# A change to a kernel

A Trainium2 kernel in Tile. Each change is traced through the code before it is run; then its result is given, and at the end why.

## The inputs

From the reference program:

~~~python
D_MODEL = 1024
BATCH = 1
SEQ = 512
DEPTH = 2
DA_HEADS = 4
DA_QK_DIM = 64
DA_V_DIM = 2 * DA_QK_DIM
DA_ROT_DIM = DA_QK_DIM // 4
ROPE_THETA = 500000.0
Q_BLOCK = 128
RET_HEADS = 4
RET_QK_DIM = 32
RET_V_DIM = 2 * RET_QK_DIM
RET_THETA = 10000.0
RET_CHUNK = 128
POOL_GROUPS = 4
POOL_DIM = 64
POOL_WINDOWS = (2, 4, 8, 16)
DA_WIDTH = DA_HEADS * DA_V_DIM
RET_WIDTH = RET_HEADS * RET_V_DIM
POOL_WIDTH = POOL_GROUPS * POOL_DIM
MIX_WIDTH = DA_WIDTH + RET_WIDTH + POOL_WIDTH
SPLIT_SIZES = (DA_HEADS * 2 * DA_QK_DIM, DA_HEADS * 2 * DA_QK_DIM, DA_WIDTH,
               RET_HEADS * RET_QK_DIM, RET_HEADS * RET_QK_DIM, RET_WIDTH, RET_WIDTH,
               POOL_WIDTH)
IN_WIDTH = 2560
D_FF = 2816
CONV_WIDTH = 3
EPS = 1e-6
N_META = 16
GRID_W = 64
GLA_HEADS = 4
GLA_DK = 64
GLA_DV = 128
GLA_KEY = GLA_HEADS * GLA_DK
GLA_VAL = GLA_HEADS * GLA_DV
GLA_RANK = 16
GLA_TAU = 16.0
CHUNK = 64
ATT_HEADS = 8
ATT_KV_HEADS = 2
HEAD_DIM = 64
ATT_Q = ATT_HEADS * HEAD_DIM
def setup_inputs(seed=0):
    out = dict(first_inputs(seed))
    for name, value in second_inputs(seed + 1).items():
        if name != "x":
            out[name + "_2"] = value
    return out
def setup_inputs(seed=0):
    import zlib
    import numpy as np
    out = dict(_drawn_inputs(seed))
    spreads = {}
    factors = {'meta_tokens_2': 3.312,
     'norm_gains_2': 4.562,
     'gla_b2_2': 5.688,
     'gla_gn_2': 8.0,
     'q_norm_2': 8.0,
     'k_norm_2': 8.0,
     'b_merge_2': 8.0,
     'final_norm_2': 2.731}
    for name, (base, spread) in spreads.items():
        noise = np.random.default_rng([zlib.crc32(name.encode()), seed]).standard_normal(out[name].shape)
        drawn = base * np.exp(spread * noise) if base else spread * noise
        out[name] = __import__('jax').numpy.asarray(drawn.astype(out[name].dtype))
    for name, factor in factors.items():
        out[name] = (out[name] * factor).astype(out[name].dtype)
    return out
~~~

## The kernel

This version passes the check below. Parts that the changes do not touch are left out, as marked.

~~~python
import math
from contextlib import ExitStack
import numpy as np
import concourse.bacc as bacc
import concourse.bass as bass
import concourse.tile as tile
from concourse import mybir
from concourse._compat import with_exitstack
from concourse.bass_utils import run_bass_kernel_spmd
F32 = mybir.dt.float32
F32R = mybir.dt.float32r
BF16 = mybir.dt.bfloat16
I32 = mybir.dt.int32
AF = mybir.ActivationFunctionType
ALU = mybir.AluOpType
AX = mybir.AxisListType
PSUM = bass.MemoryType.PSUM
D = 1024
NX = 512
NMETA = 16
T2 = NX + NMETA
NK = 8
DFF = 2816
NF = DFF // 128
L = 2
EPS = 1e-6
LAM_INIT = [0.8 - 0.6 * math.exp(-0.3 * l) for l in range(L)]
# ... lines 28 to 30 left out
SW16 = [(i + 16) % 32 for i in range(32)]
NSLOT = 63
FA = (1.5, 0.8), (1.5, 0.8)
FQ = 4.0, 4.0
LAG = 2
PO = ()
PR = 0
NO = 2
NR = 5
FRL = 1.5
FRN = 2.0
VG = 3
RG = 9
FG = (2.5, 1.0)
FR = 0.0
WB = {1024: {"raw": 3, "whi": 5, "wlo": 5}, 512: {"raw": 6, "sum": 4, "whi": 8, "wlo": 8}}
LEAD = 6
USES = {"p1": ("a",), "p2": ("b",), "p6": ("s2",), "p5": ("s1",), "p7": ("s3",), "p4": ("d",), "p3": ("s4",), "g": "ab", "u": "cd"}
ROUNDS = (8, 16, NF)
DIRECT = (0, 1), (3,)
ORD = "f A0 B0 C1 D1 f E2 F2 G3"
VQ = 1
UO = ((0, 1, 2, 3),) * 3 + ((3, 2, 1, 0),)
FD = (1.3, 1.3, 1.3, 1.3, 1.3, 1.3)
MID = 4
class Net:
    def __init__(self, ctx, tc, d):
        nc = self.nc = tc.nc
        self.tc = tc
        self.d = d
        self.n = 0
        self.xp = ctx.enter_context(tc.tile_pool(name="xp", bufs=1))
        self.cp = ctx.enter_context(tc.tile_pool(name="cp", bufs=1))
        self.sp = ctx.enter_context(tc.tile_pool(name="sp", bufs=NSLOT))
        self.mp = ctx.enter_context(tc.tile_pool(name="mp", bufs=24))
        self.qp = ctx.enter_context(tc.tile_pool(name="qp", bufs=8))
# ... lines 67 to 72 left out
        self.got = {}
        self.forms = None
        self.early = 3
        self.pinned = False
        self.last = {}
        self.cst = self.cp.tile([128, 144], F32, name="cst")
        self.v2 = self.cp.tile([128, 2 * V2 + 8], F32, name="v2")
        self.v1 = self.slot("v1")
        self.xt = [self.xp.tile([128, T2], F32, name=f"xt{k}") for k in range(NK)]
        nc.scalar.dma_start(self.v1[:, : 2 * V1], d["vec1"])
        nc.gpsimd.dma_start(self.cst, d["cst"])
        nc.scalar.dma_start(self.v2, d["vec2"])
        self.pre = []
# ... lines 86 to 89 left out
    def begin(self, srcs, T, g):
# ... lines 91 to 94 left out
        for k in range(0, NK, 2):
            for i, ((raw, _, _), s) in enumerate(zip(ws, srcs)):
                o = 128 * k % self.wu
                nc.sync.dma_start(raw[128 * k // self.wu][:, o : o + 256], s[:, 128 * k : 128 * k + 256])
                if i == 0:
                    nc.sync.dma_start(self.xt[k][:, :NX], self.d["x"][k])
            nc.sync.dma_start(self.xt[k + 1][:, :NX], self.d["x"][k + 1])
        for k in range(NK):
            nc.gpsimd.dma_start(self.xt[k][:, NX:T2], self.d["meta"][k])
# ... lines 104 to 116 left out
    def nm(self, s):
        self.n += 1
        return f"{s}_{self.n}"
    def slot(self, name, dt=F32):
        return self.sp.tile([128, T2], dt, tag="s", name=self.nm(name))
    def small(self, name, dt=F32):
        return self.mp.tile([128, 32], dt, tag="m", name=self.nm(name))
    def sq128(self, name):
        return self.qp.tile([128, 128], F32, tag="q", name=self.nm(name))
    def units(self, n):
        if n != self.wu:
            self.wstack.close()
            self.wu = n
            self.wp = self.wstack.enter_context(self.tc.tile_pool(name=f"wp{self.nm('u')}", bufs=1))
    def psum(self, block):
        if block == self.block:
            return
        self.pstack.close()
        self.block = block
        mk = lambda n, b: self.pstack.enter_context(self.tc.tile_pool(name=n, bufs=b, space=PSUM))
        if block == 1:
            self.psF, self.psA = mk("psF", 2), mk("psA", 4)
        else:
            self.psP = mk("psP", 3)
        self.psS = mk(f"psS{block}", 2)
    def P(self, name):
        return self.psP.tile([128, 2, 512], F32, tag="P", name=self.nm(name))
    def S(self, name):
        return self.psS.tile([128, 512], F32, tag="S", name=self.nm(name))
    def F(self, name):
        return self.psF.tile([128, 512], F32, tag="F", name=self.nm(name))
    def A(self, name):
        return self.psA.tile([128, 512], F32, tag="A", name=self.nm(name))
    @staticmethod
    def flat(p):
        return p.rearrange("p a b -> p (a b)")[:, 256 : 256 + T2]
    def fill(self, us):
        while us > 0:
            c = next(self.filler, None)
            if c is None:
                return
            us -= c
    def need(self, *keys):
        for k in keys:
            while k not in self.got:
                if next(self.filler, None) is None and k not in self.got:
                    raise KeyError(k)
        r = [self.got.pop(k) for k in keys]
        return r if len(r) > 1 else r[0]
    def drain(self):
        for _ in self.filler:
            pass
    def table(self, f, r):
        self.nc.scalar.activation(self.small("tab")[:1, :1], r[:1, :1], f, scale=0.0)
    def wload(self, src):
        if self.pre:
            return self.pre.pop(0)
        w = []
        for c in range(0, src.shape[-1], self.wu):
            n = min(self.wu, src.shape[-1] - c)
            raw, hi, lo = (self.wtile(t) for t in ("raw", "whi", "wlo"))
            self.nc.sync.dma_start(raw[:, :n], src[:, c : c + n])
            self.wsplit(raw, hi, lo, slice(0, n))
            w.append((hi, lo))
        return tuple(zip(*w))
    def wtiles(self):
        return tuple([self.wtile(t) for _ in range(1024 // self.wu)] for t in ("raw", "whi", "wlo"))
    def wtile(self, n):
        dt = F32 if n in ("raw", "sum") else F32R
        return self.wp.tile([128, self.wu], dt, tag=n, name=self.nm(n), bufs=WB[self.wu][n])
    def wcol(self, w, c, n):
        u, o = c // self.wu, c % self.wu
        return w[u][:, o : o + n]
    def wsplit(self, raw, hi, lo, c):
        h = self.nc.scalar.activation(hi[:, c], raw[:, c], AF.Copy)
        l = self.nc.vector.tensor_tensor(out=lo[:, c], in0=raw[:, c], in1=hi[:, c], op=ALU.subtract)
        return h, l
    def split(self, a, name):
        nc = self.nc
        T = a.shape[-1]
        h = self.slot(name + "h", F32R)
        l = self.slot(name + "l", F32R)
        nc.scalar.activation(h[:, :T], a, AF.Copy)
        nc.vector.tensor_tensor(out=l[:, :T], in0=a, in1=h[:, :T], op=ALU.subtract)
        return h, l
    def mm(self, *a, **k):
        i = self.nc.tensor.matmul(*a, **k)
        if self.pinned:
            self.tc.keep_in_program_order(i)
    def queue(self, key, i):
        if key in self.last:
            self.tc.add_manual_dep(
                i.ins, self.last[key], mybir.DependencyInfo(mybir.DependencyClass.NoSync, mybir.DependencyReason.DATA),
                reason="queue",
            )
        self.last[key] = i.ins.name
    def mm3(self, ps, w, wc, xs, T, first, last, M=128, halves=(0, 1)):
        wh, wl = w
        xh, xl = xs
        whole = T == NX and len(halves) == 2
        for i, (a, b) in enumerate(((wh, xh), (wh, xl), (wl, xh))):
            st, sp = first and i == 0, last and i == 2
# ... lines 219 to 229 left out
    def outs(self, n, T, name="g", tag=None):
        if self.block == 1:
            ps = [(tag or self.A)(name) for _ in range(n)]
            return [(p, p) for p in ps]
        ps = [self.P(name) for _ in range(n)]
        return [(p[:, 0, :], p[:, 0, :]) if T == NX else (p, self.flat(p)) for p in ps]
    def group(self, srcs, xs, T, ps, halves=((0, 1),), r=None):
        ws = [self.wload(c) for c in srcs]
        rb = None
        for hv in halves:
            for k in range(NK):
                for w, o in zip(ws, ps):
                    self.mm3(o[0], w, k * 128, xs[k], T, k == 0, k == NK - 1, halves=hv)
                if r is not None and hv is halves[-1] and k == MID:
                    rb = self.stats2(r, T)
        return rb
    def job(self, key, srcs, xs, T, evac, M=128):
        us = (6 * 0.113 if T == T2 else 3 * 0.216)
        res = []
        for i, src in enumerate(srcs):
            w = self.wload(src)
            p = self.outs(1, T, tag=self.block == 1 and self.F)[0]
            for k in range(NK):
                self.mm3(p[0], w, k * M, xs[k], T, k == 0, k == NK - 1, M)
                yield us
            res.append(evac(i, p[1]))
        self.got[key] = res[0] if len(res) == 1 else res
    def xsplit(self, k, g, c=slice(0, NX), dst=None):
        if g is None:
            return None
        nc = self.nc
        x = self.xt[k][:, c]
        h, l = dst or (self.slot("xh", F32R), self.slot("xl", F32R))
        nc.scalar.activation(h[:, c], x, AF.Copy, scale=g)
        nc.vector.scalar_tensor_tensor(out=l[:, c], in0=x, scalar=g, in1=h[:, c], op0=ALU.mult, op1=ALU.subtract)
        return h, l
    def sumsq(self, k, src, c):
        nc = self.nc
        if k == 0:
            if c.start == 0:
                self.acc = self.slot("acc")
            nc.scalar.activation(self.acc[:, c], src, AF.Square)
        else:
            sq = self.slot("sq")
            nc.scalar.activation(sq[:, c], src, AF.Square)
            nc.vector.tensor_tensor(out=self.acc[:, c], in0=self.acc[:, c], in1=sq[:, c], op=ALU.add)
    def finish(self, k, T, g):
        c = slice(0, T)
        r = self.xsplit(k, g(k), c)
        self.sumsq(k, self.xt[k][:, c], c)
        if self.forms is not None and NK // 2 <= k < NK // 2 + self.early:
            self.form(k - NK // 2, T, g)
        return r
    def form(self, k, T, g):
        nc = self.nc
        a, b = slice(0, T // 2), slice(T // 2, T)
        x1, x2 = self.xt[k], self.xt[k + NK // 2]
        g1, g2 = g(k), g(k + NK // 2)
        t, u, v = self.slot("tt"), self.slot("tu"), self.slot("tv")
        stt = lambda o, i, s, j: nc.vector.scalar_tensor_tensor(
            out=o, in0=i, scalar=s, in1=j, op0=ALU.mult, op1=ALU.subtract
        )
        nc.scalar.activation(t[:, a], x1[:, a], AF.Copy, scale=g1)
        stt(u[:, a], x1[:, b], g1, t[:, a])
        stt(v[:, a], x2[:, b], g2, u[:, a])
        nc.vector.tensor_tensor(out=u[:, b], in0=v[:, a], in1=t[:, a], op=ALU.subtract)
        stt(v[:, b], x2[:, a], g2, v[:, a])
        self.forms.append((self.split(u[:, :T], "fu"), self.split(v[:, :T], "fv")))
    def compact(self, sq, blocks, col, ps, off=0, stride=1):
        nc = self.nc
        w = col.shape[-1]
        for b in blocks:
            n = 128 if b < 4 else NMETA
            c = off + b * stride
            nc.tensor.matmul(ps[:n, c : c + w], lhsT=sq[:, b * 128 : b * 128 + n], rhs=col, start=True, stop=True)
    def rsqrt(self, ps, blocks, w, f=None, scale=None):
        nc = self.nc
        meta = 4 in blocks
        a0, n = w * blocks[0], w * (blocks[-1] + 1)
        m0 = 4 * w
        t = self.small("rs_t")
        if meta:
            nc.gpsimd.memset(t[:, m0:n], 1.0)
        parts = [(128, blocks[0], min(blocks[-1] + 1, 4))] + ([(NMETA, 4, 5)] if meta else [])
        for p, b0, b1 in parts:
            o, i = t[:p, w * b0 : w * b1], ps[:p, w * b0 : w * b1]
            if f is not None:
                ft = f[:p, b0:b1].unsqueeze(2).to_broadcast([p, b1 - b0, w])
                o3, i3 = (v.rearrange("p (b w) -> p b w", w=w) for v in (o, i))
                nc.vector.tensor_tensor(out=o3, in0=i3, in1=ft, op=ALU.mult)
                i = o
            if scale is None:
                nc.vector.tensor_scalar(out=o, in0=i, scalar1=EPS, scalar2=None, op0=ALU.add)
            else:
                nc.vector.tensor_scalar(out=o, in0=i, scalar1=scale, scalar2=EPS, op0=ALU.mult, op1=ALU.add)
        ty = self.small("rs_y")
        t, y, a, b = t[:, a0:n], ty[:, a0:n], self.small("rs_a")[:, a0:n], self.small("rs_b")[:, a0:n]
# ... lines 327 to 329 left out
        nc.vector.tensor_scalar(
            out=y.bitcast(I32), in0=a.bitcast(I32), scalar1=-1, scalar2=0x5F3759DF, op0=ALU.mult, op1=ALU.add
        )
        nc.vector.tensor_tensor(out=a, in0=y, in1=y, op=ALU.mult)
        nc.vector.tensor_tensor(out=a, in0=a, in1=t, op=ALU.mult)
        nc.vector.scalar_tensor_tensor(out=b, in0=a, scalar=-10.0 / 3, in1=a, op0=ALU.add, op1=ALU.mult)
        nc.vector.scalar_tensor_tensor(out=y, in0=b, scalar=5.0, in1=y, op0=ALU.add, op1=ALU.mult)
        nc.vector.scalar_tensor_tensor(out=a, in0=y, scalar=-0.5 * 0.375**3, in1=y, op0=ALU.mult, op1=ALU.mult)
        nc.vector.tensor_tensor(out=a, in0=a, in1=t, op=ALU.mult)
        i = nc.vector.scalar_tensor_tensor(out=y, in0=a, scalar=1.5 * 0.375, in1=y, op0=ALU.add, op1=ALU.mult)
        self.chain = i.ins.name
        return ty
# ... lines 342 to 354 left out
    def bc_ps(self, T):
        return self.S("bc") if T == NX else self.flat(self.P("bc"))
    def stats(self, T):
        ps = self.S("ssq")
        bl = range(4 if T == NX else 5)
        self.compact(self.acc, bl, self.c1024, ps)
        return self.rsqrt(ps, bl, 1)
    def stats2(self, r, T):
        rb = self.slot("rbc")
        for bl in (range(4),) if T == NX else (range(4), (4,)):
            bc = self.S("bc")
            t0 = 128 * bl[0]
            n = min(T - t0, NX)
            self.bcast(r, bl, bc, base=t0)
            self.nc.scalar.copy(rb[:, t0 : t0 + n], bc[:, :n])
        return rb
    def mul_r(self, ps, rb, name):
        T = ps.shape[-1]
        t = self.slot(name)
        self.nc.vector.tensor_tensor(out=t[:, :T], in0=ps, in1=rb[:, :T], op=ALU.mult)
        return t
    def rope(self, t, C, Sn, mask, T, name, pool=None):
        nc = self.nc
        s = self.slot(name + "s")
        nc.vector.stream_shuffle(out=s[:, :T], in_=t[:, :T], mask=mask)
        o = self.slot(name)
        (pool or nc.vector).tensor_tensor(out=o[:, :T], in0=t[:, :T], in1=C[:, :T], op=ALU.mult)
        nc.vector.tensor_tensor(out=s[:, :T], in0=s[:, :T], in1=Sn[:, :T], op=ALU.mult)
        nc.vector.tensor_tensor(out=o[:, :T], in0=o[:, :T], in1=s[:, :T], op=ALU.add)
        return o
    def load(self, name, src, n):
        t = self.slot(name)
        self.nc.gpsimd.dma_start(t[: src.shape[0], :n], src)
        return t
    def c1(self, l, off):
        return lambda k: self.v1[:, l * V1 + off + k : l * V1 + off + k + 1]
    def evac_y(self, m, ps, c, gcol, y=None):
        nc = self.nc
        y = y or self.slot("y")
        self.sumsq(m, ps, c)
        nc.scalar.activation(y[:, c], ps, AF.Copy, scale=gcol(m))
        return y
    def out1(self, srcs, ks, ins, ys, gcol, next_g, tn):
# ... lines 398 to 401 left out
        H = (slice(0, 256), slice(256, NX))
# ... lines 403 to 434 left out
    def mixer1(self, l, xs):
        nc, d = self.nc, self.d
        wi = d["w_in"]
        T = NX
        B4 = range(4)
        V = slice(0, NX)
# ... lines 441 to 482 left out
        def job_u1():
            w = self.wload(wi[l, 5])
            p = self.A("u1")
            for k in range(NK):
                self.mm3(p, w, k * 128, xs[k], T, k == 0, k == NK - 1)
                yield 0.65
            self.got["u1"] = p
        def evac_g(i, p):
            g = self.mul_r(p, rb, "gr")
            nc.scalar.activation(g[:, V], g[:, V], AF.Silu)
            return g
# ... lines 494 to 511 left out
        PE_ = lambda m: nc.gpsimd if m in PO else nc.vector
# ... lines 513 to 533 left out
        def jobs():
            yield from job_u1()
            yield from job_vr()
            for h in range(5):
                if h == VG:
                    yield from self.job("g", [wi[l, 2], wi[l, 3]], xs, T, evac_g)
                if h == VQ:
                    yield from job_vda()
                if h == 4:
                    break
                yield from self.job(("qk", h), [wi[l, 6 + 2 * h], wi[l, 7 + 2 * h]], xs, T, evac_qk)
# ... lines 545 to 572 left out
        def pool_out(i, pl):
            py = self.S("py")
            nc.tensor.matmul(py, lhsT=pw[:, 128 * i : 128 * i + 128], rhs=pl[:, V], start=True, stop=True)
            yp = self.slot("yp")
            nc.scalar.activation(yp[:, V], py, AF.Copy, scale=self.c1(l, 35)(i))
            return self.split(yp[:, V], "op")
# ... lines 579 to 644 left out
        def ret_gate():
            gs = self.need("g")
            for i, os in enumerate(o_ret):
                nc.vector.tensor_tensor(out=os[:, V], in0=os[:, V], in1=gs[i][:, V], op=ALU.mult)
                o_ret[i] = mixl[4 + i] = self.split(os[:, V], "ore")
        mbf = self.cp.tile([128, 128], BF16, name=self.nm("mbf"), tag="mbf")
        ibf = self.cp.tile([128, 128], BF16, name=self.nm("ibf"), tag="ibf")
# ... lines 652 to 674 left out
        worder = [6, 7, 4, 5, 0, 1, 2, 3]
        def s1(h, i):
            if i == UO[h][0]:
                qk[h] = self.need(("qk", h))
# ... lines 679 to 693 left out
        def sB(h, i, st, scs):
# ... lines 695 to 712 left out
            return p[0]
        def s2(h, i, p):
            n = 128 * (i + 1)
            tr = self.S("dtr")
            for j in range(i + 1):
                nc.tensor.transpose(tr[:, 128 * j : 128 * j + 128], p[:, 128 * j : 128 * j + 128], self.ident)
            return tr
        def sD(h, i, tr):
            n = 128 * (i + 1)
            at = self.slot("dat")
            nc.scalar.copy(at[:, :n], tr[:, :n])
            return at
        od = {}
        def s3(h, i, at):
            if i == UO[h][0]:
                od[h] = self.S("od"), self.small("dss")
            o, ss = od[h]
            c = slice(128 * i, 128 * i + 128)
            for j in range(i + 1):
                nc.tensor.matmul(
                    o[:, c], lhsT=at[:, 128 * j : 128 * j + 128], rhs=vda[j][:, 128 * h : 128 * h + 128],
                    start=j == 0, stop=j == i,
                )
        def s4(h, i):
            o, ss = od[h]
            sq = self.sq128("dsq")
# ... lines 739 to 752 left out
        def fin2(os):
            tr = self.S("dto")
            for b in B4:
                c = slice(128 * b, 128 * b + 128)
                nc.tensor.transpose(tr[:, c], os[:, c], self.ident)
            h, l = self.slot("odh", F32R), self.slot("odl", F32R)
            g = nlam[:, 1:2]
            nc.scalar.activation(h[:, V], tr, AF.Copy, scale=g)
            nc.vector.scalar_tensor_tensor(
                out=l[:, V], in0=tr, scalar=g, in1=h[:, V], op0=ALU.mult, op1=ALU.subtract
            )
            o_da.append((h, l))
        mixl = {6: o_pool[0], 7: o_pool[1]}
        wouts = {}
        def wo_group(ms, tag):
            p = self.outs(len(ms), T, "wo", tag)
            w = [self.wload(d["w_out"][l, m]) for m in ms]
            wouts[ms] = (p, w)
            for n, k in enumerate(worder[:7]):
                while len(o_da) <= k if k < 4 else k not in mixl:
                    yield 1e9
                src = o_da[k] if k < 4 else mixl[k]
                for j in range(len(ms)):
                    self.mm3(p[j][0], w[j], 128 * k, src, T, n == 0, False)
                    yield 0.65
        def tail_jobs(t):
            yield from t
            yield from wo_group((0, 1), self.F)
        self.filler = tail_jobs(self.filler)
        q4 = []
        N = 16
# ... lines 784 to 816 left out
        for _ in wo_group((2, 3), self.A):
# ... lines 818 to 835 left out
    def mlp1(self, l, xs, next_g, tn):
        nc, d = self.nc, self.d
        V = slice(0, NX)
# ... lines 839 to 842 left out
        def conv(m):
            cs = []
            for c, u in zip((m, m + NF), pend[m]):
                o = self.slot("cc")
                nc.scalar.activation(o[:, V], u[:, 16:T2], AF.Identity, scale=w2(c), bias=cb(c))
                for s, w in ((15, w1), (14, w0)):
                    nc.vector.scalar_tensor_tensor(
                        out=o[:, V], in0=u[:, s : s + NX], scalar=w(c), in1=o[:, V], op0=ALU.mult, op1=ALU.add
                    )
                cs.append(o)
            nc.scalar.activation(cs[0][:, V], cs[0][:, V], AF.Gelu_apprx_tanh)
            nc.vector.tensor_tensor(out=cs[1][:, V], in0=cs[0][:, V], in1=cs[1][:, V], op=ALU.mult)
            acts.append(self.split(cs[1][:, V], "ca"))
        self.psum(1)
        for m in range(NF):
            if m == 0:
                p4 = self.outs(4, NX, "up")
                p2 = self.outs(2, NX, "up", self.F)
                r = self.stats(NX)
                src = [up[l, i // 2 + NF * (i % 2)] for i in range(6)]
                self.group(src[:4], xs, NX, p4, halves=((0,), (1,)))
                self.group(src[4:5], xs, NX, p2[:1])
                rb = self.group(src[5:], xs, NX, p2[1:], r=r)
            if m < 3:
                ps = (p4 + p2)[2 * m : 2 * m + 2]
            else:
                ps = self.outs(2, NX, "up")
# ... lines 870 to 872 left out
            for p in ps:
                u = self.slot("cu")
                nc.gpsimd.memset(u[:, 14:16], 0.0)
                nc.vector.tensor_tensor(out=u[:, 16:T2], in0=p[1], in1=rb[:, V], op=ALU.mult)
                us.append(u)
# ... lines 878 to 883 left out
        gcol = self.c1(l, 24)
        srcs = lambda m: d["w_down"][l, m]
        for m in range(NK - 1):
            p = self.outs(1, NX, "dn")[0]
            self.down(srcs(m), acts, NX, p)
            ys.append(self.evac_y(m, p[1], V, gcol))
        return self.out1(
            [[srcs(NK - 1)]], [(0, 128 * k, k) for k in range(NF)], acts, ys, gcol, next_g, tn
        )
    def down(self, src, acts, T, p):
        n = len(acts)
        for k in range(n):
            if 128 * k % self.wu == 0:
                w = self.wload(src[:, 128 * k : min(128 * k + self.wu, 128 * n)])
            self.mm3(p[0], w, 128 * k % self.wu, acts[k], T, k == 0, k == n - 1)
    def c2(self, l, off):
        return lambda k: self.v2[:, l * V2 + off + k : l * V2 + off + k + 1]
    def parts_of(self, gsrc, usrc):
        nc = self.nc
        t = {}
        def get(n):
            if n in t:
                return t[n]
            if n in "abcd":
                h = slice(512 * (n in "bd"), 512 * (n in "bd") + 512)
                t[n] = self.wtile("raw")
                self.queue("raw", nc.sync.dma_start(t[n], (gsrc if n in "ab" else usrc)[:, h]))
            else:
                i, j = {"s1": "cd", "s2": ("s1", "a"), "s3": "ac", "s4": ("b", "s2")}[n]
                i, j = get(i), get(j)
                t[n] = self.wtile("sum")
                op = ALU.add if n == "s1" else ALU.subtract
                self.queue("sum", nc.vector.tensor_tensor(out=t[n], in0=i, in1=j, op=op))
            return t[n]
        def parts(n):
            h, l = self.wtile("whi"), self.wtile("wlo")
            ih, il = self.wsplit(get(n), h, l, slice(0, 512))
            self.queue("whi", ih)
            self.queue("wlo", il)
            return h, l
        return parts
    def prod(self, o, w, xs, c, first):
        for k in range(NK // 2):
            l = slice(128 * k, 128 * k + 128)
            for i, (a, b) in enumerate(((0, 0), (0, 1), (1, 0))):
                self.mm(
                    o, lhsT=w[a][:, l], rhs=xs[k][b][:, c], start=first and k == 0 and i == 0,
                    stop=k == NK // 2 - 1 and i == 2, skip_group_check=not first,
                )
    def whole(self, i, xs, T, rb, act):
        ps = {}
        def one(o):
            def go(w, kd):
                p = self.outs(1, T, "gu")[0]
                w = tuple(zip(*w))
                for k in range(NK):
                    self.mm3(p[0], w, k * 128, xs[k], T, k == 0, k == NK - 1)
                ps[o] = self.mul_r(p[1], rb, "fg") if o == "g" else p[1]
                if o == "u":
                    act(i, ps["g"], ps["u"], False)
            return go
        return {"g": one("g"), "u": one("u")}
    def strassen(self, i, xs, T, rb, act):
        nc = self.nc
        h = T // 2
        a, b = slice(0, h), slice(h, T)
        x1, x2 = xs[: NK // 2], xs[NK // 2 :]
        f1, f2 = zip(*self.forms)
        s, u = self.slot("fg"), self.slot("fu")
        tt = lambda o, i, j, op: nc.vector.tensor_tensor(out=o, in0=i, in1=j, op=op)
        bank = lambda kd, n: self.P(n)[:, 0, :h] if kd == "P" else self.S(n)[:, :h]
        ps = {}
        def p1(w, kd):
            Y = ps["Y"] = bank(kd, "y")
            self.prod(Y, w[0], x1, a, True)
            nc.scalar.copy(s[:, a], Y)
        def p2(w, kd):
            X = bank(kd, "x")
            self.prod(X, w[0], x2, a, True)
            tt(s[:, a], X, s[:, a], ALU.add)
        def p6(w, kd):
            self.prod(ps["Y"], w[0], f2, a, False)
            nc.scalar.copy(s[:, b], ps["Y"])
        def p5(w, kd):
            Z = ps["Z"] = bank(kd, "z")
            self.prod(Z, w[0], f1, a, True)
        def p7(w, kd):
            self.prod(ps["Y"], w[0], f1, b, False)
            nc.scalar.copy(u[:, b], ps["Y"])
            tt(u[:, b], ps["Z"], u[:, b], ALU.add)
        def p4(w, kd):
            self.prod(ps["Y"], w[0], f2, b, False)
            nc.scalar.copy(u[:, a], ps["Y"])
        def p3(w, kd):
            self.prod(ps["Z"], w[0], x2, b, False)
            tt(s[:, b], ps["Z"], s[:, b], ALU.add)
            act(i, s, u[:, :T], True)
        return {"p1": p1, "p2": p2, "p6": p6, "p5": p5, "p7": p7, "p4": p4, "p3": p3}
    @staticmethod
    def product_order(kinds):
        LAT = 24
        need = {"p6": ("p1",), "p5": ("p1",), "p7": ("p6", "p5"), "p4": ("p7",), "p3": ("p7",), "p2": ("p1",)}
        takes = {"p1": "PS", "p5": "SP", "p2": "SP", "g": "P", "u": "P"}
        frees = {"p4": "p1", "p3": "p5", "p2": "p2", "g": "g", "u": "u"}
        left = [(m, o) for m, kd in enumerate(kinds) for o in (("p1", "p2", "p6", "p5", "p7", "p4", "p3") if kd == "7" else ("g", "u"))]
        end, out, t = {}, [], 0
        pool, has = {"P": [0] * 3, "S": [0] * 2}, {}
        inf = 10**9
        while left:
            first = left[0][0]
            best = None
            for m, o in left:
                if m > first + 1:
                    break
                if any((m, d) not in end for d in need.get(o, ())):
                    continue
                at = max([t] + [end[m, d] + (0 if (d, o) in (("p1", "p2"), ("p1", "p5"), ("p5", "p7")) else LAT) for d in need.get(o, ())])
                kd = None
                if o in takes:
                    at, _, kd = min((max(at, min(pool[q])), j, q) for j, q in enumerate(takes[o]))
                    if at >= inf:
                        continue
                if best is None or at < best[0]:
                    best = (at, m, o, kd)
            at, m, o, kd = best
            t = at + (48 if o in ("g", "u") else 12)
            end[m, o] = t
            left.remove((m, o))
            if kd:
                j = pool[kd].index(min(pool[kd]))
                pool[kd][j] = inf
                has[m, o] = kd, j
            if o in frees:
                q, j = has[m, frees[o]]
                pool[q][j] = t + LAT
            out.append((m, o, kd))
        return out
    def ffn2(self, l, f, xs, g, next_g, out=None):
        nc, d = self.nc, self.d
        T = NX if (l, f) == (L - 1, 1) else T2
# ... lines 1024 to 1030 left out
        if (l, f) == (0, 0):
            r = self.stats(T)
            for n in (3,) + (1,) * (NR - 3):
                ps = self.outs(n, T, "gu")
                o = len(done)
                last = o + n == NR
                hv = ((0,), (1,)) if n > 1 else ((0, 1),)
                rb = self.group(srcs[o : o + n], xs, T, ps, halves=hv, r=r if last else None)
                for p in ps:
                    if last:
                        done.append(self.mul_r(p[1], rb, "fg")[:, :T])
                        continue
                    t = self.slot("gur")
                    nc.scalar.copy(t[:, :T], p[1])
                    done.append(t[:, :T])
                for _ in range(2 * (n > 1) + (n == 1 and not last)):
                    self.form(len(self.forms), T, g)
        def act(i, s, u, scale):
            if scale:
                nc.vector.tensor_tensor(out=s[:, :T], in0=s[:, :T], in1=rb[:, :T], op=ALU.mult)
            nc.scalar.activation(s[:, :T], s[:, :T], AF.Silu)
            nc.vector.tensor_tensor(out=s[:, :T], in0=s[:, :T], in1=u, op=ALU.mult)
            acts[i] = self.split(s[:, :T], "fa")
        new = []
        seven = lambda m: not (m in DIRECT[bool(done)] or done[2 * m : 2 * m + 2])
        def forms(n=NK // 2):
            for _ in range(min(n, NK // 2 - len(self.forms))):
                self.form(len(self.forms), T, g)
        ahead = [2 * m for m in range(2)] if not done else [4, 0, 2]
        m0 = 0
        for m1 in ROUNDS:
            ms = list(range(m0, m1))
            if ahead and not done:
                po = self.outs(3, T, "gu")
                r = self.stats(T)
                rb = self.group(srcs[:3], xs, T, po, r=r)
                done_ = [p[1] for p in po]
            for o in ahead:
                ps = (done or done_)[o : o + 2]
                if len(ps) == 1:
                    p = self.outs(1, T, "gu")
                    self.group([srcs[o + 1]], xs, T, p)
                    ps = ps + [p[0][1]]
                gt = ps[0] if o == 4 else self.mul_r(ps[0], rb, "fg")
                if not done:
                    act(o // 2, gt, ps[1], False)
                forms(1 + (o == 0) - (o == 4))
                if done:
                    act(o // 2, gt, ps[1], False)
                ms = ms[1:]
            if ahead:
                self.last["wlo"] = self.last["sum"] = self.chain
            ahead = ()
            forms()
            self.pinned = True
            get, w, do = {}, {}, {}
            order = self.product_order(["7" if seven(m) else "2" for m in ms])
            for n in range(len(order) + LEAD):
                if n < len(order):
                    i, o, _ = order[n]
                    if i not in get:
                        get[i] = self.parts_of(srcs[2 * ms[i]], srcs[2 * ms[i] + 1])
                    w[i, o] = [get[i](p) for p in USES[o]]
                if n >= LEAD:
                    i, o, kd = order[n - LEAD]
                    m = ms[i]
                    if i not in do:
                        f = self.strassen if seven(m) else self.whole
                        do[i] = f(m - m0, xs, T, rb, act)
                    do[i][o](w.pop((i, o)), kd)
            self.pinned = False
            fin = m1 == NF
            if fin:
                self.forms, self.early = self.next_forms, 2
            dsrc = lambda i: dw[i][:, 128 * m0 : 128 * m1]
            for i in range(NK - 2 if fin and out is not None else NK):
                p = self.outs(1, T, "dn")[0]
                self.down(dsrc(i), acts, T, p)
# ... lines 1109 to 1112 left out
                )
                nc.vector.tensor_tensor(out=xv, in0=t[:, :T], in1=xv, op=ALU.add)
                if fin:
                    new.append(self.finish(i, T, next_g))
            if fin and out is not None:
                self.ending(out, [self.wload(dsrc(i)) for i in (NK - 2, NK - 1)], acts, rb)
            acts.clear()
            m0 = m1
        return new
    def ending(self, out, ws, acts, rf):
        nc = self.nc
        ps = [[self.outs(1, NX, "dn")[0][0] for _ in ws], [self.outs(1, NX, "dn")[0][0], self.S("dl")]]
        n = len(acts)
        bcs = []
        for hf in range(2):
            c = slice(256 * hf, 256 * hf + 256)
            bl = (2 * hf, 2 * hf + 1)
            for m, p, w in zip((NK - 2, NK - 1), ps[hf], ws):
# ... lines 1131 to 1136 left out
                )
                nc.vector.tensor_tensor(out=xv, in0=t[:, c], in1=xv, op=ALU.add)
                self.sumsq(m, xv, c)
            pss = self.S("ssq")
            self.compact(self.acc, bl, self.c1024, pss)
            bc = self.S("bc")
            self.bcast(self.rsqrt(pss, bl, 1), bl, bc)
# ... lines 1144 to 1148 left out
    def finals(self, out, rb, c):
        nc = self.nc
        for k in range(NK):
            y = self.slot("fy")
            nc.vector.scalar_tensor_tensor(
                out=y[:, c], in0=self.xt[k][:, c], scalar=self.v2[:, 2 * V2 + k : 2 * V2 + k + 1],
                in1=rb[:, c], op0=ALU.mult, op1=ALU.mult,
            )
            (nc.sync if k % 2 else nc.scalar).dma_start(out[k][:, c], y[:, c])
    def mixer2(self, l, xs, next_g):
        nc, d = self.nc, self.d
        last = l == L - 1
        T = T2
        TO = NX if last else T2
        B5 = range(5)
        BO = range(4 if last else 5)
        self.psum(2)
        w2 = d["w_in2"]
        PERM = lambda b: (128, b * 128) if b < 4 else (NMETA, NX)
# ... lines 1168 to 1182 left out
        def to_tok(t, blocks):
            p = self.P("tt")
            for b in blocks:
                n, t0 = PERM(b)
                o = p[:, 0, t0 : t0 + 128] if b < 4 else p[:n, 1, :128]
                nc.tensor.transpose(o, t[:, t0 : t0 + n], self.ident)
            return p
        va = [self.slot("va") for _ in range(4)]
        vam = self.slot("vam")
        def evac_t(name):
            return lambda i, p: self.mul_r(p, rb, name)
        def evac_raw(i, p):
            t = self.slot("qx")
            nc.scalar.copy(t, p)
            return t
        def evac_lr(i, p):
            lr = self.slot("lr")
            nc.vector.tensor_tensor(out=lr[:32], in0=p[:32], in1=rb[:32], op=ALU.mult)
            nc.gpsimd.memset(lr[32:33, :], 1.0)
            return lr
        def put_v(h, t):
            p = to_tok(t, B5)
            for b in range(4):
                nc.scalar.copy(va[b][:, 128 * h : 128 * h + 128], p[:, 0, 128 * b : 128 * b + 128])
            nc.scalar.copy(vam[:NMETA, 128 * h : 128 * h + 128], p[:NMETA, 1, :128])
        def gate(i, m):
            g = self.need(("g", i, m))
            nc.scalar.activation(g[:, :TO], g[:, :TO], AF.Sigmoid, bias=self.c2(l, 32 + 8 * i)(m))
            return g
# ... lines 1212 to 1243 left out
        def qk_norm(t, name):
            sq = self.slot("qsq")
            nc.scalar.activation(sq, t, AF.Square)
            vs = self.S("qva")
            self.compact(sq, B5, self.hm64, vs, 0, 2)
            rv = self.rsqrt(vs, B5, 2, r2)
            for p, b0, b1 in ((128, 0, 4), (NMETA, 4, 5)):
                o = rv[:p, 2 * b0 : 2 * b1].rearrange("p (b w) -> p b w", w=2)
                nc.vector.tensor_tensor(
                    out=o, in0=o, in1=r[:p, b0:b1].unsqueeze(2).to_broadcast([p, b1 - b0, 2]), op=ALU.mult
                )
            return rv
        def q_ready(j, t):
            rv = qk_norm(t, "q")
            sc = self.small("qsc")
            nc.vector.tensor_scalar(out=sc[:, 0:8], in0=rv[:, 0:8], scalar1=0.125, scalar2=None, op0=ALU.mult)
            nc.vector.tensor_scalar(out=sc[:, 8:16], in0=rv[:, 0:8], scalar1=-0.125, scalar2=None, op0=ALU.mult)
            q = self.rope(t, qc, qs, SW16, T, "qxr")
            if not last:
                bc = self.S("bcm")
                self.bcast(rv, (4,), bc, heads=2, base=NX)
                nc.vector.tensor_tensor(out=mq32[:, 16 * j : 16 * j + 16], in0=q[:, NX:T2], in1=bc[:, :NMETA], op=ALU.mult)
            return q, sc
# ... lines 1267 to 1298 left out
        def q_stack(q):
            res = []
            for hf in range(2):
                a, o = slice(64 * hf, 64 * hf + 64), slice(64 - 64 * hf, 128 - 64 * hf)
                s = self.slot("qst", F32R)
                nc.scalar.activation(s[a], q[a], AF.Copy)
                nc.vector.tensor_tensor(out=s[o], in0=q[a], in1=s[a], op=ALU.subtract)
                res.append(s)
            return res
        def s1(sc, terms):
            for jj, kc in ((0, slice(0, 256)), (1, slice(256, T2))):
                o = sc[:, 0, 256:512] if jj == 0 else sc[:, 1, 0 : T2 - 256]
                ops = [(q, kk) for q, hf in terms for kk in kst[hf]]
                for i, (q, kk) in enumerate(ops):
                    nc.tensor.matmul(o, lhsT=q, rhs=kk[:, kc], start=i == 0, stop=i == len(ops) - 1)
        def softmax(sc, scale, nscale):
            st = self.small("st")
            f = self.flat(sc)
            nc.vector.reduce_max(out=st[:, 0:1], in_=f, axis=AX.X)
            nc.vector.tensor_scalar(out=st[:, 1:2], in0=st[:, 0:1], scalar1=nscale, scalar2=None, op0=ALU.mult)
            p = self.slot("pp")
            nc.scalar.activation(p, f, AF.Exp, scale=scale, bias=st[:, 1:2], accum_out=st[:, 2:3])
            nc.vector.reciprocal(out=st[:, 3:4], in_=st[:, 2:3])
            nc.vector.tensor_scalar_mul(p, p, st[:, 3:4])
            return sc, p
        def s2(sc, p):
            tr = self.S("ptr")
            for b in range(4):
                nc.tensor.transpose(tr[:, 128 * b : 128 * b + 128], p[:, 128 * b : 128 * b + 128], self.ident)
            trm = sc[:NMETA, 1, 384:512]
            nc.tensor.transpose(trm, p[:, NX:T2], self.ident)
            pt, ptm = self.slot("pt"), self.sq128("ptm")
            nc.scalar.copy(pt[:, :NX], tr)
            nc.scalar.copy(ptm[:NMETA, :], trm)
            return pt, ptm
        def s3(o, ptp, n=128):
            for b in range(5):
                for hf in range(2):
                    a = slice(64 * hf, 64 * hf + 64)
                    pt, ptm = ptp[hf]
                    c = slice(0, 128) if n == 128 else a
                    lh = vb[:, 128 * b + 64 * hf : 128 * b + 64 * hf + 64] if b < 4 else vbm[:NMETA, a]
                    rh = pt[:, 128 * b + c.start : 128 * b + c.stop] if b < 4 else ptm[:NMETA, c]
                    nc.tensor.matmul(o[a], lhsT=lh, rhs=rh, start=b == 0, stop=b == 4)
        o_b = []
        def evac_o(j, o):
            h, lo = self.slot("obh", F32R), self.slot("obl", F32R)
            nc.scalar.activation(h[:, :NX], o, AF.Copy)
            nc.vector.tensor_tensor(out=lo[:, :NX], in0=o, in1=h[:, :NX], op=ALU.subtract)
            o_b.append((h, lo))
# ... lines 1349 to 1351 left out
        N = len(units)
# ... lines 1353 to 1408 left out
        gt, ab = [], []
# ... lines 1410 to 1432 left out
        def v_of(b, h):
            return va[b][:, 128 * h : 128 * h + 128] if b < 4 else vam[:NMETA, 128 * h : 128 * h + 128]
        qd, kd, sm = {}, {}, {}
        seqs = [[4, 0, 1, 2, 3], [3, 2, 1, 0] if last else [3, 2, 1, 0, 4]]
        def g1(f, dr):
            ap = self.P("ga")
            af = ap.rearrange("p a b -> p (a b)")
# ... lines 1440 to 1461 left out
            return f, dr, em
        def g2(f, dr, em):
            bl = sorted(seqs[dr][:-1])
            tk, tkm = self.slot("kt"), None
# ... lines 1466 to 1515 left out
        for b in BO:
# ... lines 1517 to 1528 left out
            for dr in range(2):
                A = self.slot("A")
# ... lines 1531 to 1619 left out
    def final(self, out):
        self.finals(out, self.stats2(self.stats(NX), NX), slice(0, NX))
ALL = ("m1", 0), ("f1", 0), ("m1", 1), ("f1", 1), ("f2", 0, 0), ("m2", 0), ("f2", 0, 1), ("f2", 1, 0), ("m2", 1), ("f2", 1, 1), ("end",)
# ... lines 1623 to 1666 left out
def fcol(v):
    return np.ascontiguousarray(np.asarray(v).reshape(-1, 128).T)
def chunks(w):
    *b, K, M = w.shape
    nb = len(b)
    w = w.reshape(*b, K // 128, 128, M // 128, 128)
    w = w.transpose(*range(nb), nb + 2, nb + 1, nb, nb + 3)
    return np.ascontiguousarray(w.reshape(*b, M // 128, 128, K))
def constants():
# ... lines 1676 to 1688 left out
    def table(rot, width, theta, reps):
        inv = f(theta) ** (-np.arange(0, rot, 2, dtype=f) / f(rot))
        ang = (pos[:, None] * inv[None, :].astype(f)).astype(f)
        cs, sn = np.cos(ang).astype(f).T, np.sin(ang).astype(f).T
        h = rot // 2
        C = np.ones((width, NX), f)
        S = np.zeros((width, NX), f)
        C[:h], C[h:rot] = cs, cs
        S[:h], S[h:rot] = -sn, sn
        return np.stack([np.tile(C, (reps, 1)), np.tile(S, (reps, 1))])
# ... lines 1699 to 1716 left out
    colp = np.tile(np.arange(64), NX // 64).astype(f)
    C = np.ones((64, T2), f)
    S = np.zeros((64, T2), f)
# ... lines 1720 to 1724 left out
    c["rope_ax"] = np.stack([np.tile(C, (2, 1)), np.tile(S, (2, 1))])
# ... lines 1726 to 1810 left out
def kernel(**inputs):
    arrays = layout(inputs)
    nc = bacc.Bacc("TRN2", target_bir_lowering=False, num_devices=1)
    d = {
        n: nc.dram_tensor(n, v.shape, mybir.dt.from_np(v.dtype), kind="ExternalInput").ap()
        for n, v in arrays.items()
    }
    out = nc.dram_tensor("out", (NK, 128, NX), F32, kind="ExternalOutput").ap()
# ... lines 1819 to 1825 left out
~~~

## The check

Each version is built for the chip and then run in the instruction-level simulator with its race detector on. The run must end, and the outputs must be finite and agree with the reference within bounds. A version can fail by a data race, a semaphore race, a deadlock, NaN or inf, wrong values, a read of memory that it has not written, or a refusal by the build. The simulator fills memory that was never written with NaN and refuses most reads of bytes that still belong to an earlier tile. Tile gives a tile its slot at its first write; tiles of one tag take their slots in the order in which the code first writes them, while other ready work may be reordered; a deadlock over slots is found when the kernel is built. The race detector takes semaphore waits and drains, with what follows from them, as order. Queue order serves between TensorE's matmuls and transposes, except in the row-tile case below; on another engine it does not order a compute instruction's write after an earlier compute instruction's read, whatever the distance. It also counts as data races, when nothing orders them, two engines on one PSUM bank and 32-partition quadrant, reads included; two matmuls from different row tiles of one tiling mode into one bank and quadrant; and two Pool instructions in which different Q7 cores both read or both write the same 16 partitions, the cores being counted from each operand's start partition. A wait on an engine's compute instruction covers its earlier compute instructions. Most reads of SBUF or PSUM bytes last written under another tensor's name are refused, padding included.

## Change 1, to the kernel above

~~~diff
--- before.py
+++ after.py
@@ -43,9 +43,10 @@
 RG = 9
 FG = (2.5, 1.0)
 FR = 0.0
-WB = {1024: {"raw": 3, "whi": 5, "wlo": 5}, 512: {"raw": 6, "sum": 4, "whi": 8, "wlo": 8}}
+WB = {1024: {"raw": 3, "whi": 5, "wlo": 5}, 512: {"raw": 6, "sum": 3, "acc": 3, "whi": 7, "wlo": 7}}
 LEAD = 6
-USES = {"p1": ("a",), "p2": ("b",), "p6": ("s2",), "p5": ("s1",), "p7": ("s3",), "p4": ("d",), "p3": ("s4",), "g": "ab", "u": "cd"}
+AHEAD = 5
+USES = {"p1": ("a",), "p2": ("b",), "p6": ("t2",), "p5": ("t1",), "p7": ("t4",), "p4": ("d",), "p3": ("t3",), "g": "ab", "u": "cd"}
 ROUNDS = (8, 16, NF)
 DIRECT = (0, 1), (3,)
 ORD = "f A0 B0 C1 D1 f E2 F2 G3"
@@ -182,7 +183,7 @@
     def wtiles(self):
         return tuple([self.wtile(t) for _ in range(1024 // self.wu)] for t in ("raw", "whi", "wlo"))
     def wtile(self, n):
-        dt = F32 if n in ("raw", "sum") else F32R
+        dt = F32 if n in ("raw", "sum", "acc") else F32R
         return self.wp.tile([128, self.wu], dt, tag=n, name=self.nm(n), bufs=WB[self.wu][n])
     def wcol(self, w, c, n):
         u, o = c // self.wu, c % self.wu
@@ -286,15 +287,18 @@
         x1, x2 = self.xt[k], self.xt[k + NK // 2]
         g1, g2 = g(k), g(k + NK // 2)
         t, u, v = self.slot("tt"), self.slot("tu"), self.slot("tv")
-        stt = lambda o, i, s, j: nc.vector.scalar_tensor_tensor(
-            out=o, in0=i, scalar=s, in1=j, op0=ALU.mult, op1=ALU.subtract
+        stt = lambda o, i, s, j, op=ALU.subtract: nc.vector.scalar_tensor_tensor(
+            out=o, in0=i, scalar=s, in1=j, op0=ALU.mult, op1=op
         )
-        nc.scalar.activation(t[:, a], x1[:, a], AF.Copy, scale=g1)
-        stt(u[:, a], x1[:, b], g1, t[:, a])
-        stt(v[:, a], x2[:, b], g2, u[:, a])
-        nc.vector.tensor_tensor(out=u[:, b], in0=v[:, a], in1=t[:, a], op=ALU.subtract)
+        nc.scalar.activation(t[:, a], x1[:, b], AF.Copy, scale=g1)
+        stt(u[:, a], x1[:, a], g1, t[:, a])
+        stt(u[:, b], x2[:, b], g2, t[:, a])
+        stt(v[:, a], x1[:, a], g1, u[:, b], ALU.add)
         stt(v[:, b], x2[:, a], g2, v[:, a])
-        self.forms.append((self.split(u[:, :T], "fu"), self.split(v[:, :T], "fv")))
+        h, l = self.slot("fvh", F32R), self.slot("fvl", F32R)
+        nc.scalar.activation(h[:, :T], v[:, :T], AF.Copy, scale=-1.0)
+        stt(l[:, :T], v[:, :T], -1.0, h[:, :T])
+        self.forms.append((self.split(u[:, :T], "fu"), (h, l)))
     def compact(self, sq, blocks, col, ps, off=0, stride=1):
         nc = self.nc
         w = col.shape[-1]
@@ -901,19 +905,23 @@
     def parts_of(self, gsrc, usrc):
         nc = self.nc
         t = {}
+        src = {n: (gsrc if n in "ab" else usrc)[:, 512 * (n in "bd") : 512 * (n in "bd") + 512] for n in "abcd"}
+        of = {"t1": "cd", "t2": ("t1", "a"), "t3": ("t2", "b")}
+        def ahead(n):
+            if n in of:
+                for x in of[n]:
+                    ahead(x)
+            elif n not in t:
+                t[n] = self.wtile("acc" if n == "t4" else "raw")
+                self.queue("raw", nc.sync.dma_start(t[n], src["a" if n == "t4" else n]))
+                if n == "t4":
+                    nc.gpsimd.dma_start(t[n], src["c"], accum_op=ALU.add)
         def get(n):
-            if n in t:
-                return t[n]
-            if n in "abcd":
-                h = slice(512 * (n in "bd"), 512 * (n in "bd") + 512)
-                t[n] = self.wtile("raw")
-                self.queue("raw", nc.sync.dma_start(t[n], (gsrc if n in "ab" else usrc)[:, h]))
-            else:
-                i, j = {"s1": "cd", "s2": ("s1", "a"), "s3": "ac", "s4": ("b", "s2")}[n]
-                i, j = get(i), get(j)
+            ahead(n)
+            if n not in t:
+                i, j = (get(x) for x in of[n])
                 t[n] = self.wtile("sum")
-                op = ALU.add if n == "s1" else ALU.subtract
-                self.queue("sum", nc.vector.tensor_tensor(out=t[n], in0=i, in1=j, op=op))
+                self.queue("sum", nc.vector.tensor_tensor(out=t[n], in0=i, in1=j, op=ALU.add))
             return t[n]
         def parts(n):
             h, l = self.wtile("whi"), self.wtile("wlo")
@@ -921,7 +929,7 @@
             self.queue("whi", ih)
             self.queue("wlo", il)
             return h, l
-        return parts
+        return parts, ahead
     def prod(self, o, w, xs, c, first):
         for k in range(NK // 2):
             l = slice(128 * k, 128 * k + 128)
@@ -1049,7 +1057,10 @@
             if scale:
                 nc.vector.tensor_tensor(out=s[:, :T], in0=s[:, :T], in1=rb[:, :T], op=ALU.mult)
             nc.scalar.activation(s[:, :T], s[:, :T], AF.Silu)
-            nc.vector.tensor_tensor(out=s[:, :T], in0=s[:, :T], in1=u, op=ALU.mult)
+            if scale:
+                nc.vector.scalar_tensor_tensor(out=s[:, :T], in0=u, scalar=-1.0, in1=s[:, :T], op0=ALU.mult, op1=ALU.mult)
+            else:
+                nc.vector.tensor_tensor(out=s[:, :T], in0=s[:, :T], in1=u, op=ALU.mult)
             acts[i] = self.split(s[:, :T], "fa")
         new = []
         seven = lambda m: not (m in DIRECT[bool(done)] or done[2 * m : 2 * m + 2])
@@ -1085,12 +1096,16 @@
             self.pinned = True
             get, w, do = {}, {}, {}
             order = self.product_order(["7" if seven(m) else "2" for m in ms])
-            for n in range(len(order) + LEAD):
-                if n < len(order):
-                    i, o, _ = order[n]
+            for n in range(-AHEAD, len(order) + LEAD):
+                if n + AHEAD < len(order):
+                    i, o, _ = order[n + AHEAD]
                     if i not in get:
                         get[i] = self.parts_of(srcs[2 * ms[i]], srcs[2 * ms[i] + 1])
-                    w[i, o] = [get[i](p) for p in USES[o]]
+                    if o == "p7":
+                        get[i][1]("t4")
+                if 0 <= n < len(order):
+                    i, o, _ = order[n]
+                    w[i, o] = [get[i][0](p) for p in USES[o]]
                 if n >= LEAD:
                     i, o, kd = order[n - LEAD]
                     m = ms[i]
~~~

### Trace

1. The diff, hunk by hunk.
 - `WB[512]`: `sum` 4 to 3, new tag `acc` 3, `whi` and `wlo` 8 to 7 each. `AHEAD = 5` is new. `USES` names t1..t4 in place of s1..s4.
 - `wtile`: `acc` is F32.
 - `form`: new combinations in slots t, u, v; the second form is split negated into slots `fvh` and `fvl`.
 - `parts_of`: `ahead` issues raw DMAs. t4 is a sync DMA of `a` into `acc`, then a gpsimd DMA of `c` with `accum_op=ALU.add`. t1, t2 and t3 are sums in `sum`.
 - `act`: with `scale`, u is multiplied by -1.
 - The round loop: t4 is prefetched five products early.

2. Space. At wu = 512 each tile is 2 KiB per partition. Before: 6+4+8+8 = 26 tiles. After: 6+3+3+7+7 = 26. The total is unchanged.

3. Is the algebra right? Write x1a, x1b, x2a, x2b with gains applied. `t` = x1b, u[a] = x1a-x1b, u[b] = x2b-x1b, v[a] = x1a+x2b-x1b, v[b] = x2a-v[a]. f1 is u and f2 is -v.
 - p1: Y = a·x1a. p6 adds (a+c+d)(x1b-x1a-x2b) and s[b] takes Y.
 - p5: Z = (c+d)(x1a-x1b). p7 adds (a+c)(x2b-x1b), so Y = -c·x1a + d(x1b-x1a-x2b), and u[b] = Y+Z = -(c·x1b+d·x2b).
 - p4 adds d(x1a+x2b-x1b-x2a): Y = -(c·x1a+d·x2a).
 - p3: Z + s[b] = a·x1b + b·x2b, with the c and d terms cancelling.
 So the gate is right and up is negated, which `scalar=-1.0` undoes. `whole` passes False and keeps its sign. The values are right.

4. Are all bytes of u and v written before the split? u[a], u[b], v[a], v[b] are each written once, and t is read only in its `a` half. Yes.

5. Is the accumulating DMA legal and ordered? It is float32 to float32, issued from GpSimd; the Trainium skill's DMA page ties per-element accumulate to that path. It must follow the first DMA's completion; both write the same tile, and Tile tracks that write-after-write and waits. The split reads the tile after both.

6. Does the `raw` tag, with 6 slots, still fit? For m0 and m1 the loads run a0, b0, c0, d0, a1, b1, c1, d1. By c1, a0 and c0 have had their last readers (t2 and t1). b0 (until t3), d0, a1, b1, c1, d1 make six, which fits. `acc` holds at most about two t4 tiles, since p7s lie some five to eight places apart against a lookahead of 5.

7. Do 7 `whi` slots suffice? Items n-6..n hold seven tiles when all are sevens. A mixed list needs more, but then the waiting split depends on matmuls that do not depend on it.

8. Does `sum`, now 3 slots, fit? That needs the product order, taken for eight sevens: round two, ms 8..15, where `seven(m)` is true throughout (`done[16:18]` is empty). Start times, each product taking 12, LAT 24:
 - p1_0 at 0, p2_0 12 (S0 free at 48), p5_0 24 on S1, p6_0 36, p1_1 48, p2_1 60 (S0 free at 96), p7_0 72, p6_1 84, p5_1 96 on S0, p4_0 108, p3_0 120 (S1 free at 156).
 - p7_1 132, p1_2 144, p2_2 156 (S1 free at 192), p4_1 168, p3_1 180 (S0 free at 216), p6_2 192, p5_2 204 on S1.
 - p1_3 216, p7_2 228, p2_3 240 (S0 free at 276).
 - At t = 252: p4_2 and p3_2 are at 264, p6_3 is at 252, p5_3 is at 252 through P. p6_3 comes first in `left` and `at < best[0]` is strict, so p6_3 wins; t = 264.
 - p4_2 at 264, then p3_2 at 276. p5_3, also possible at 276, stands later in `left`. So p3_2 precedes p5_3.

9. The `sum` tiles along that order. At m0 and m1: p6_1 makes t1_1 and t2_1 beside t2_0, three tiles; p5_1 splits t1_1 before p3_0 needs t3_0. It fits. Around p3_1, t2_1 and t3_1 are live, and t1_2 and t2_2 come after. It fits.
 At m2 and m3: t2_2 is live, because t3_2 reads it (`"t3": ("t2", "b")`). p6_3 calls get("t2"), which makes t1_3 then t2_3. Three slots are now taken. p3_2 then makes t3_2, a fourth tile.

10. Can any of the three be released before t3_2 is written?
 - t2_2: an operand of the add that writes t3_2, so no.
 - t2_3: still to be read by t3_3, whose add is behind t3_2's in `self.queue("sum", ...)`. No.
 - t1_3: its t2_3 reader is done; its other reader is the split for p5_3. That split's activation goes through `self.queue("whi", ih)`, so it is held behind p3_2's activation, which reads t3_2. No.
 Reordering ready work cannot help: the chain edges bind it. The cycle is t3_2's slot, t1_3's release, p5_3's split, p3_2's split, t3_2.

11. Does that count agree with the passing constants? Earlier, at the same point, s2_2, s1_3, s2_3 and s4_2 were live, with s3_2 already split at p7_2. That is four, exactly the old `sum` of 4. Moving t4 to `acc` does not lower this peak, since s3 was not part of it.

12. Left out: the `units` calls, so group sizes at wu = 512 outside `ffn2` are not all visible. Within it, three sources need six `whi` tiles, under 7.

13. Weighing: algebra, space and the accumulate close. The slot cycle on `sum` is fixed by the code's order and the queue edges, so it would hold on every schedule, and it should be found when the kernel is built. The forecast is a deadlock over the `sum` slots.

Verdict before the run: it deadlocks (chance of passing: 5 in 100).

### Result

The version deadlocked.

~~~text
DeadlockException: Deadlock detected!
Tile sum_2172_11550 (needed by I-11551, InstTensorTensor from kernel.py::924) is waiting for a slot of tag 'sum' of pool 'wpu_1967' (bufs=3); all of that tag's slots are held by sum_2142_11395, sum_2164_11505, sum_2165_11507.
Tile raw_2204_11830 (needed by I-11833, InstDMACopy from kernel.py::179) is waiting for a slot of tag 'raw' of pool 'wpu_1967' (bufs=6); all of that tag's slots are held by raw_2129_11331, raw_2159_11482, raw_2163_11503, raw_2193_11736, raw_2196_11766, raw_2201_11800.
If the tiles on a line above must be live at the same time, raise bufs= for their tag or give some of them another tag.
  line 1834, in kernel: with tile.TileContext(nc) as tc:
~~~

## Trying a fix

Steps 9 and 10 found it: `sum_2172` is a `t3`, and `sum_2142`, `sum_2164` and `sum_2165` are its own `t2` and the next index's `t1` and `t2`. The `raw_2204` line follows from it. `sum` needs a fourth slot; `acc` can give one.

~~~diff
--- before.py
+++ after.py
@@ -44,5 +44,5 @@
 FG = (2.5, 1.0)
 FR = 0.0
-WB = {1024: {"raw": 3, "whi": 5, "wlo": 5}, 512: {"raw": 6, "sum": 3, "acc": 3, "whi": 7, "wlo": 7}}
+WB = {1024: {"raw": 3, "whi": 5, "wlo": 5}, 512: {"raw": 6, "sum": 4, "acc": 2, "whi": 7, "wlo": 7}}
 LEAD = 6
 AHEAD = 5
~~~

Only two indices are open at once, and `t1` is split before its index's `p3`, so `sum` never needs more than four. Between `p7` of m and of m+2 stand at least `p4`, `p3`, `p1`, `p6` and `p5`; the distance of six exceeds `AHEAD`, so two `acc` slots serve. The total stays at 26 tiles. The remaining risk is a fault in the accumulating DMA or the new forms, which the build failure hid. Chance of passing: 85 in 100.

The patched version passed the check.

The patched version passed, so four `sum` and two `acc` slots suffice for this check, and the `raw` wait went with no change to `raw`; it was not run on a chip. The patch cures the fault and keeps the whole change. It gives up the third `acc` slot. Making `product_order` emit an index's p3 ahead of the next index's p6 would be another place to mend; that was not run.

## Why change 1 failed

`"sum": 3` is one slot short for the order that `product_order` emits. The rule comes from the code: `self.queue("sum", ...)` and `self.queue("whi", ih)` chain the adds and splits in code order, so no later split can free a slot for a tile that waits. The passing kernel was protected by `"sum": 4`, which held exactly this peak.

On a chip. The build stops while the instructions are being ordered, so no program exists and nothing reaches a chip.

The trace in hindsight. Steps 8 to 10 decided it: the order p6_3, p4_2, p3_2, p5_3, the three live sums, and the chain that stops any early release. The recounted times agree, with p3_2 and p5_3 both possible at 276 and p3_2 earlier in `left`. Step 11 also holds.

The trace took round two; the message does not say which round or call stopped. Step 12 rested on the unseen `units` calls. The patched version keeps the algebra, the accumulate, `raw` at 6 and `whi`/`wlo` at 7, so its pass settles the doubts of steps 3, 5, 6 and 7 for this check. Its `"acc": 2` agrees with the two live `acc` tiles of step 6.

To carry over. When a change moves one kind of tile to a new tag and shrinks the old one, recount the old tag's peak along the emitted order: the moved tile may not have been live at that peak, and chained producers and readers can keep a reordering from freeing a slot.
